# A change to a kernel

A Trainium2 kernel in raw Bass. Each change is traced through the code before it is run; then its result is given, and at the end why.

## The inputs

From the reference program:

~~~python
D_MODEL = 1024
BATCH = 1
SEQ = 512
DEPTH = 1
HG_HEADS = 4
HG_DK = 128
HG_DV = 128
HG_K = HG_HEADS * HG_DK
HG_V = HG_HEADS * HG_DV
HG_CHUNK = 64
NSA_HEADS = 8
NSA_KV = 2
NSA_DH = 64
NSA_HPG = NSA_HEADS // NSA_KV
NSA_Q = NSA_HEADS * NSA_DH
NSA_KVW = NSA_KV * NSA_DH
CMP_BLOCK = 32
CMP_STRIDE = 16
CMP_HID = 128
SEL_BLOCK = 64
SEL_TOPK = 8
WINDOW = 512
Q_BLOCK = 128
FORCE_BONUS = 1000.0
REL_BUCKETS = 32
REL_MAX_DIST = 1024
D_FF = 4 * D_MODEL
EPS = 1e-6
NEG_BIG = -1e30
_SPLITS = (HG_K, HG_K, HG_V, HG_V, NSA_Q, NSA_KVW, NSA_KVW, NSA_KVW, NSA_KVW, NSA_KVW, NSA_KVW, 3 * NSA_HEADS, D_MODEL, D_MODEL)
IN_COLS = sum(_SPLITS)
kernel_name = "hybrid_hgrn2_nsa_block"
_drawn_inputs = setup_inputs
def setup_inputs(seed: int = 0) -> dict:
    key = jax.random.key(seed)
    ks = jax.random.split(key, 17)
    f32 = jnp.float32
    def nrm(k, shape, scale):
        return jax.random.normal(k, shape, f32) * scale
    def gain(k, shape):
        return 1.0 + 0.02 * jax.random.normal(k, shape, f32)
    return {
        "x": nrm(ks[0], (BATCH, SEQ, D_MODEL), 1.0),
        "rel_bias": nrm(ks[1], (REL_BUCKETS, NSA_HEADS), 0.5),
        "hg_lb_logits": nrm(ks[2], (DEPTH, HG_K), 0.5),
        "norm_mix": gain(ks[3], (DEPTH, D_MODEL)),
        "w_in": nrm(ks[4], (DEPTH, D_MODEL, IN_COLS), D_MODEL ** -0.5),
        "hg_out_gain": gain(ks[5], (DEPTH, HG_DV)),
        "nsa_qk_gain": gain(ks[6], (DEPTH, 4, NSA_DH)),
        "cmp_pos": nrm(ks[7], (DEPTH, 2, CMP_BLOCK, NSA_DH), 0.02),
        "cmp_w1": nrm(ks[8], (DEPTH, 2, CMP_BLOCK * NSA_DH, CMP_HID), (CMP_BLOCK * NSA_DH) ** -0.5),
        "cmp_b1": nrm(ks[9], (DEPTH, 2, CMP_HID), 0.01),
        "cmp_w2": nrm(ks[10], (DEPTH, 2, CMP_HID, NSA_DH), CMP_HID ** -0.5),
        "w_branch_a": nrm(ks[11], (DEPTH, HG_V, D_MODEL), HG_V ** -0.5),
        "w_branch_b": nrm(ks[12], (DEPTH, NSA_Q, D_MODEL), NSA_Q ** -0.5),
        "w_out": nrm(ks[13], (DEPTH, D_MODEL, D_MODEL), D_MODEL ** -0.5),
        "norm_mlp": gain(ks[14], (DEPTH, D_MODEL)),
        "w_up": nrm(ks[15], (DEPTH, D_MODEL, D_FF), D_MODEL ** -0.5),
        "w_down": nrm(ks[16], (DEPTH, D_FF, D_MODEL), 0.5 * D_FF ** -0.5),
    }
def setup_inputs(seed=0):
    import zlib
    import numpy as np
    out = dict(_drawn_inputs(seed))
    spreads = {}
    factors = {'norm_mix': 3.583,
     'hg_out_gain': 7.643,
     'nsa_qk_gain': 8.0,
     'cmp_pos': 35.0,
     'cmp_b1': 57.837,
     'norm_mlp': 15.783,
     'rel_bias': 5.58}
    for name, (base, spread) in spreads.items():
        noise = np.random.default_rng([zlib.crc32(name.encode()), seed]).standard_normal(out[name].shape)
        drawn = base * np.exp(spread * noise) if base else spread * noise
        out[name] = jnp.asarray(drawn.astype(out[name].dtype))
    for name, factor in factors.items():
        out[name] = (out[name] * factor).astype(out[name].dtype)
    return out
~~~

## The kernel

This version passes the check below. Parts that the changes do not touch are left out, as marked.

~~~python
from contextlib import ExitStack
import numpy as np
import concourse.bass as bass
from concourse import mybir
F32 = mybir.dt.float32
F32R = mybir.dt.float32r
U8 = mybir.dt.uint8
ACT = mybir.ActivationFunctionType
ALU = mybir.AluOpType
AX_X = mybir.AxisListType.X
P = 128
D = 1024
S = 512
KT = D // P
ST = S // P
HG = 4
NH = 8
DH = 64
NCMP = 31
FF = 4096
EPS = 1e-6
BIG = 1e30
CW = 1024
NRAW = 4
NSPLIT = 2
# ... lines 26 to 29 left out
CHUNKS = [f"{a}{h}" for h in range(HG) for a in "fq"] + [f"i{c}" for c in range(4)]
CHUNKS += ["kc", "vc", "ks", "kw", "nq0", "nq1", "nq2", "nq3", "m0", "m1", "m2"]
CHUNKS += ["g0", "c00", "g1", "c01", "g2", "c10", "g3", "c11"]
# ... lines 33 to 44 stand in the diff
LAG = 3
VALUES = LAG + 2
GB_AFTER = {3: "gb2", 8: "gb3", 12: "gb4", 20: "gb5", 28: "gb6", 33: "gb7"}
# ... lines 48 to 53 left out
def build_block(nc, xT, w, oh, masks, ident_in, small_in, w2, rel, scratch, skewed, out):
    with ExitStack() as ctx:
        base = (nc.sbuf_base + 31) // 32 * 32
        def at(name, kb, shape, dt=F32):
            return nc.alloc_sbuf_tensor_at(name, shape, dt, offset=base + int(kb * 1024))
        def sem(name):
            return ctx.enter_context(nc.semaphore(name))
        ones = at("ones", 0, [P, P])
        pair_ones = at("pair_ones", 0.5, [P, P])
        ident = at("ident", 1, [P, P])
        mask = at("mask", 1.5, [P, 6 * 256], U8)
        mask_f = at("mask_f", 190.5, [P, 5 * 16 + 32])
        small = at("small", 3.75, [P, 128])
# ... lines 67 to 69 left out
        eps = small[:, 64:65]
# ... lines 71 to 73 left out
        wraw = at("wraw", 36.5, [P, NRAW, CW])
        wsp = at("wsp", 52.5, [P, 2, NSPLIT, CW], F32R)
        whi, wlo = wsp[:, 0], wsp[:, 1]
# ... lines 77 to 97 left out
        rstd = at("rstd", 184.5, [P, 2, S])
        tmp = at("tmp", 188.5, [P, S])
# ... lines 100 to 109 left out
        bias = at("bias", 100.5, [P, NH, S])
# ... lines 111 to 114 left out
        p_ring = [at(f"p_ring{n}", kb, [P, 2, S]) for n, kb in enumerate((136.5, 140.5, 132.5))]
        p_last = [at("p_last0", 202.5, [P, S]), at("p_last1", 1.5, [P, S])]
        obhi = at("obhi", 84.5, [P, 4, S], F32R)
        vc = at("vc", 176.5, [P, 2, DH])
# ... lines 119 to 131 stand in the diff
        mins = small[:, 80:88].rearrange("p (r g) -> p r g", r=4)
        mc, sumc, okc = (cst[:, n:n + 8] for n in (112, 120, 128))
        wcs = [cst[:, 136:144], small[:, 96:104]]
# ... lines 135 to 142 left out
        hraw = at("hraw", 178.5, [P, 256])
        kcn = at("kcn", 4.25, [P, 32])
# ... lines 145 to 151 stand in the diff
        w1_in = [sem(f"w1_in{n}") for n in range(4)]
        w1_hi, w1_lo, w2_hi = sem("w1_hi"), sem("w1_lo"), sem("w2_hi")
# ... lines 154 to 163 left out
        free = [sem("bank0_read"), sem("bank1_read")]
        stat_in = sem("stat_in")
        stat_out = sem("stat_out")
        pair_read = sem("pair_read")
        rs_ready = sem("rs_ready")
        rs_used = sem("rs_used")
        act_step = sem("act_step")
        dve_step = sem("dve_step")
# ... lines 172 to 205 left out
        pv_done = [sem("pv_done0"), sem("pv_done1")]
        p_exp, w_ready, ob_hi, ob_lo = (sem(n) for n in ("p_exp", "w_ready", "ob_hi", "ob_lo"))
# ... lines 208 to 214 stand in the diff
                          "ga3"]
        users += ["ga4", "ga5", "ga6", "ga7", "gb0", "gb1"]
# ... lines 217 to 223 left out
        U0 = len(users)
# ... lines 225 to 244 left out
        cv_kept_at = [None, gates[1][:, 5, :], gates[1][:, 6, :], gates[1][:, 7, :]]
        def x_part(a, b):
# ... lines 247 to 252 stand in the diff
            def load(c, slot):
                sp.dma_start(wraw[:, slot, :], w[c]).then_inc(w_landed[slot], 16)
            load(0, 0)
            for n, (a, b) in enumerate(X_PARTS):
                sp.dma_start(x0[:, a:b, :], x_part(a, b)).then_inc(x_in[n], 16)
            for n in range(4):
                q = slice(256 * n, 256 * n + 256)
                sp.dma_start(wraw[:, 1, q], w1_quarter(n)).then_inc(w1_in[n], 16)
            for c in range(2, FIRST):
                if c >= NRAW:
                    sp.wait_ge(w_split, c - NRAW + 1)
                load(c, c % NRAW)
                if c == 2:
# ... lines 266 to 275 stand in the diff
                pool.tensor_scalar(whi[:, two, :], wraw[:, raw, :], 1.0, 0.0, ALU.mult, ALU.add).then_inc(w_hi, 1)
                pool.wait_ge(w_hi, c + 1)
                pool.tensor_tensor(wlo[:, two, :], wraw[:, raw, :], whi[:, two, :].bitcast(F32),
                                   ALU.subtract).then_inc(w_split, 1)
            def split_straight(c):
                pool.wait_ge(w_landed[c % NRAW], 16 * (c // NRAW + (c % NRAW != 1)))
                if c >= NSPLIT:
                    pool.wait_ge(w_used, c - NSPLIT + 1)
                split(c, c % NRAW, c % NSPLIT)
            pool.wait_ge(w_landed[0], 16)
            for half in range(2):
                c = slice(512 * half, 512 * half + 512)
                pool.tensor_scalar(whi[:, 0, c], wraw[:, 0, c], 1.0, 0.0, ALU.mult, ALU.add).then_inc(
                    half_split, 1)
                pool.wait_ge(half_split, 2 * half + 1)
                pool.tensor_tensor(wlo[:, 0, c], wraw[:, 0, c], whi[:, 0, c].bitcast(F32), ALU.subtract).then_inc(
# ... lines 292 to 304 left out
            pool.sem_inc(w_hi, 1)
            pool.tensor_tensor(wlo[:, 0, :], wraw[:, 2, :], whi[:, 0, :].bitcast(F32), ALU.subtract).then_inc(w_split, 1)
            for c in range(3, AT["gb2"] + 1):
                split_straight(c)
            def scale(t):
# ... lines 310 to 313 left out
                for g in range(2):
                    p_ = p_tile(t, g, n)
                    c = 3 * (4 * g + i) + 1 + b
                    pool.tensor_scalar(p_, p_, rinv[:, t % 4, g:g + 1], gate3[:, qb, c:c + 1], ALU.mult, ALU.mult
                                       ).then_inc(p_scaled[g], 1)
            for t in range(NT + 2):
                if t < NT:
# ... lines 321 to 335 stand in the diff
                c = AT[name]
                pe.wait_ge(w_split, c + 1)
                return whi[:, c % NSPLIT, :], wlo[:, c % NSPLIT, :]
            def claim(name):
                n = USE[name]
                if n >= 2:
                    pe.wait_ge(free[n % 2], n // 2)
                return bank[n % 2]
            def three(out_, wh, wl, mh, ml, first, last):
                pe.matmul(out_, wh, mh, start=first, stop=False)
                pe.matmul(out_, wh, ml, start=False, stop=False)
                return pe.matmul(out_, wl, mh, start=False, stop=last)
            def project(name, hi=None, lo=None, each_k=None):
                hi = hhi if hi is None else hi
                lo = hlo if lo is None else lo
                wh, wl = take(name)
# ... lines 352 to 364 left out
            def stat_pair(a, b):
# ... lines 366 to 368 left out
                for n in range(2):
                    for g in range(2):
                        rows = slice(64 * (g ^ n), 64 * (g ^ n) + 64)
# ... lines 372 to 374 left out
            def first_projection(n, each_k):
                if n < 2:
                    wh, wl = whi[:, n, :], wlo[:, n, :]
                else:
                    wh, wl = take(CHUNKS[n])
# ... lines 380 to 414 left out
            def token_major(names, tiles, cols):
                k = 0
                for name, nk in zip(names, tiles):
                    wh, wl = take(name)
# ... lines 419 to 661 left out
            def c_values(k):
# ... lines 663 to 666 left out
                for i in range(4):
                    rows = slice(32 * i, 32 * i + 32)
# ... lines 669 to 698 left out
            def part_of_gb7(k0, k1):
                wh, wl = take("gb7")
# ... lines 701 to 725 left out
            for n in range(KT):
                wh, wl = take(f"ab{n}")
                for j, (hi, lo) in enumerate(((oahi, oalo), (obhi, oblo))):
                    if n == 0 and j == 1:
                        pe.wait_ge(ob_lo, ST)
# ... lines 731 to 735 left out
                    for k in range(4):
                        c = slice((4 * j + k) * P, (4 * j + k + 1) * P)
                        last = three(to[:], wh[:, c], wl[:, c], hi[:, k, :], lo[:, k, :], k == 0, k == 3)
                last.then_inc(w_used, 1)
            def mix_split(k):
# ... lines 741 to 786 stand in the diff
            act.preload_act_table_set("natural_log_exp_and_others")
            steps = [0]
            def link(ins):
                steps[0] += 1
                ins.then_inc(act_step, 1)
                act.wait_ge(act_step, steps[0])
            rs = [0]
            outs = [0]
            def inverse_rms(name, dim, n=S):
                outs[0] += 1
                act.wait_ge(stat_out, outs[0])
                to = rstd[:, rs[0] % 2, 0:n] if name != "stat_x" else rx[:]
                source = bank_of(name) if name != "stat_x" else bank[5]
# ... lines 800 to 857 left out
            def blocks(j, part, halves=(0, 1)):
                source = (kc_raw, vc_raw)[j][:] if part == 0 else raw_lo[:, j, :].bitcast(F32)
# ... lines 860 to 889 left out
            for j in range(4):
                rows, c = slice(32 * j, 32 * j + 32), slice(32 * j, 32 * j + 32)
# ... lines 892 to 967 left out
            def inverse_rms_of_two():
# ... lines 969 to 973 left out
                for n in range(2):
                    rows = slice(64 * n, 64 * n + 64)
# ... lines 976 to 1042 left out
            for a, b in X_PARTS:
                act.dma_start(x2[:, a:b, :], x_part(a, b)).then_inc(x_again, 16)
            for name in ("gb6", "gb7"):
                act.wait_ge(free[USE[name] % 2], USE[name] // 2 + 1)
            def mix_high(n):
                act.wait_ge(mix_f, n + 1)
                act.activation(hhi[:, n, :], bank[2 + 2 * n % 4][:], ACT.Copy).then_inc(mix_hi, 1)
# ... lines 1050 to 1057 left out
            for n in range(KT):
                act.wait_ge(x2_ready, n + 1)
                act.activation(ghi[:, n, :], x2[:, n, :], ACT.Copy, scale=g_mlp[:, n:n + 1]).then_inc(h_hi, 1)
# ... lines 1061 to 1085 stand in the diff
            def link(ins):
                steps[0] += 1
                ins.then_inc(dve_step, 1)
                dve.wait_ge(dve_step, steps[0])
            def leave(ins, name):
                ins.then_inc(free[USE[name] % 2], 1)
            dve.memset(ones[:], 1.0).then_inc(set_up, 1)
# ... lines 1093 to 1369 left out
            def shift(t, g):
# ... lines 1371 to 1375 left out
                dve.tensor_tensor_reduce(
                    out=p_tile(t, g, n), in0=score_bank(t, g)[:, 0:n], in1=bias[:, 4 * g + gi // 2, S - n:S],
                    scale=1.0, scalar=3.0e38, op0=ALU.add, op1=ALU.min, accum_out=mins[:, t % 4, g:g + 1]
# ... lines 1379 to 1428 left out
            for n in range(KT):
# ... lines 1430 to 1435 left out
                dve.tensor_tensor(y_a[:], y_a[:], gates[1][:, n, :], ALU.add).then_inc(mix_f, 1)
                mix_low(n)
            dve.wait_ge(x_again, 16 * len(X_PARTS))
            def g_low(n):
                dve.wait_ge(h_hi, n + 1)
                dve.scalar_tensor_tensor(glo[:, n, :], x2[:, n, :], g_mlp[:, n:n + 1], ghi[:, n, :].bitcast(F32),
                                         ALU.mult, ALU.subtract).then_inc(g_lo, 1)
            for n in range(KT):
                dve.wait_ge(w_used, AT[f"wo{n}"] + 1)
                link(dve.tensor_tensor(x2[:, n, :], x2[:, n, :], bank_of(f"wo{n}")[:], ALU.add))
                dve.sem_inc(x2_ready, 1)
# ... lines 1447 to 1449 left out
                if n == 0:
                    link(dve.tensor_copy(tmp[:], sq[:, 0, :]))
# ... lines 1452 to 1488 stand in the diff
    df = np.maximum(d, 1).astype(np.float32)
    large = 16 + (np.log(df / np.float32(16)) / np.float32(np.log(64.0)) * np.float32(16)).astype(np.int32)
    bucket = np.where(d < 16, d, np.minimum(large, 31))
    oh = np.zeros((33, TW), np.float32)
# ... lines 1493 to 1502 left out
def lay_out(inputs):
# ... lines 1504 to 1506 left out
    hq, hf_, hi, hg, nq, kc, vc, ks, vs, kw, vw, ng, ga, gb = (
        w_in[:, offs[n]:offs[n + 1]] for n in range(14))
    def tiles(m):
        return m.reshape(-1, P, m.shape[1]).transpose(1, 0, 2).reshape(P, -1)
# ... lines 1511 to 1527 left out
        for half in range(2):
# ... lines 1529 to 1531 left out
    for n in range(KT):
        c = slice(n * P, n * P + P)
        w[AT[f"ga{n}"]] = tiles(ga[:, c])
        w[AT[f"gb{n}"]] = tiles(gb[:, c])
        w[AT[f"ab{n}"], :, 0:512] = tiles(wa[:, c])
        w[AT[f"ab{n}"], :, 512:1024] = tiles(wb[pairs][:, c])
# ... lines 1538 to 1552 stand in the diff
    gqk = inputs["nsa_qk_gain"][0]
    pos = inputs["cmp_pos"][0].reshape(2, 16, 2, 64).transpose(2, 3, 0, 1).reshape(P, 32)
# ... lines 1555 to 1568 left out
def kernel(**inputs):
# ... lines 1570 to 1572 left out
    arrays = {f"in_{n}": np.ascontiguousarray(a) for n, a in lay_out(
        {n: np.asarray(a) for n, a in inputs.items()}).items()}
    aps = {n[3:]: nc.dram_tensor(n, a.shape, mybir.dt.from_np(a.dtype), kind="ExternalInput").ap()
# ... lines 1576 to 1582 stand in the diff
~~~

## The check

Each version is built for the chip and then run in the instruction-level simulator with its race detector on. The run must end, and the outputs must be finite and agree with the reference within bounds. A version can fail by a data race, a semaphore race, a deadlock, NaN or inf, wrong values, a read of memory that it has not written, or a refusal by the build. The simulator fills memory that was never written with NaN and refuses most reads of bytes that still belong to an earlier tile. The race detector takes semaphore waits and drains, with what follows from them, as order. Queue order serves between TensorE's matmuls and transposes, except in the row-tile case below; on another engine it does not order a compute instruction's write after an earlier compute instruction's read, whatever the distance. It also counts as data races, when nothing orders them, two engines on one PSUM bank and 32-partition quadrant, reads included; two matmuls from different row tiles of one tiling mode into one bank and quadrant; and two Pool instructions in which different Q7 cores both read or both write the same 16 partitions, the cores being counted from each operand's start partition. A wait on an engine's compute instruction covers its earlier compute instructions. Most reads of SBUF or PSUM bytes last written under another tensor's name are refused, padding included.

## Change 1, to the kernel above

~~~diff
--- before.py
+++ after.py
@@ -33,12 +33,21 @@
 CHUNKS += [f"{a}{n}" for a in ("ga", "gb") for n in range(KT)]
 CHUNKS += [f"ab{n}" for n in range(KT)] + [f"wo{n}" for n in range(KT)]
 N_STRAIGHT = len(CHUNKS)
-HALVES = 2
-UP_T = FF // P // HALVES
-N_CHUNKS = N_STRAIGHT + HALVES * (UP_T + KT * UP_T // KT)
+QUARTERS = 4
+UP_T = FF // P // QUARTERS
+PAIRS = UP_T // 2
+N_CHUNKS = N_STRAIGHT + QUARTERS * 2 * UP_T
 AT = {name: n for n, name in enumerate(CHUNKS)}
-FIRST = N_CHUNKS % 4 + 4
-POOL_FIRST = N_CHUNKS % 4 + 48
+FIRST = N_STRAIGHT % 4 + 4
+FORMS = ["u11", "u12", "u22", "s1", "s3", "s2", "s4"]
+PRODUCTS = [("s1", "t1", "c"), ("u11", "b11", "a"), ("s3", "t3", "b"), ("s4", "b22", "c"), ("s2", "t2", "b"),
+            ("u12", "b21", "a"), ("u22", "t4", "b")]
+SPLITS = [part for _, part, _ in PRODUCTS]
+PLAIN = [part for part in SPLITS if part[0] == "b"]
+SUMS = [part for part in SPLITS if part[0] == "t"]
+RAW_PARTS = ["b12", "b11", "b22", "b21"]
+STEPS = UP_T + 2 * len(SPLITS)
+POOL_HI = 4
 SMALL = 55
 N_CONSTS = 5
 NT = 32
@@ -119,13 +128,21 @@
         pc = [at("pc0", 177, [P, 256]), at("pc1", 202.5, [P, 256])]
         pcT = [at("pcT0", 128.5, [P, S]), at("pcT1", 130.5, [P, S])]
         x2 = at("x2", 100.5, [P, KT, S])
-        uhi = at("uhi", 116.5, [P, UP_T, S], F32R)
-        ulo = at("ulo", 148.5, [P, UP_T, S], F32R)
+        wsp2 = at("wsp2", 4.5, [P, 2, NSPLIT, CW], F32R)
+        wraw2 = at("wraw2", 20.5, [P, 4, CW])
+        fhi = at("fhi", 116.5, [P, PAIRS, 7, 256], F32R)
+        flo = at("flo", 144.5, [P, PAIRS, 7, 256], F32R)
+        t_sum = at("t_sum", 172.5, [P, 2, CW])
+        r_ring = at("r_ring", 180.5, [P, 2, S])
+        s24 = at("s24", 184.5, [P, S])
+        ue = at("ue", 1.5, [P, S])
+        sum1, sum5, sum7, sum67, sum21 = (at(f"sum{n}", 186.5 + 4 * k, [P, 2, S])
+                                          for k, n in enumerate((1, 5, 7, 67, 21)))
+        fin = at("fin", 68.5, [P, 8, S])
+        xt = at("xt", 84.5, [P, 2, S])
+        r2 = small[:, 68:72]
         ghi = at("ghi", 68.5, [P, KT, S], F32R)
         glo = at("glo", 84.5, [P, KT, S], F32R)
-        r_ring = at("r_ring", 4.5, [P, 2, S])
-        u_ring = at("u_ring", 8.5, [P, 2, S])
-        t_ring = at("t_ring", 12.5, [P, 2, S])
         gate3 = cst[:, 0:96].rearrange("p (t c) -> p t c", t=ST)
         sums = cst[:, 96:104].rearrange("p (r g) -> p r g", r=4)
         rinv = cst[:, 104:112].rearrange("p (r g) -> p r g", r=4)
@@ -145,7 +162,6 @@
         bank = [ctx.enter_context(nc.psum_tensor(f"bank{n}", [P, 512], F32)) for n in range(8)]
         w_landed = [sem(f"w_landed{n}") for n in range(NRAW)]
         w_split = sem("w_split")
-        w_open = sem("w_open")
         w_hi = sem("w_hi")
         w_used = sem("w_used")
         x_in = [sem(f"x_in{n}") for n in range(len(X_PARTS))]
@@ -208,7 +224,17 @@
         gate_sig = sem("gate_sig")
         mix_f, mix_hi, mix_lo = sem("mix_f"), sem("mix_hi"), sem("mix_lo")
         x2_ready, x2_sq, sq_sum = sem("x2_ready"), sem("x2_sq"), sem("sq_sum")
-        relu_d, u_t, u_f, u_hi, u_lo = (sem(n) for n in ("relu_d", "u_t", "u_f", "u_hi", "u_lo"))
+        m_landed = [sem(f"m_landed{n}") for n in range(8)]
+        up_low, plain_low, sum_low = sem("up_low"), sem("plain_low"), sem("sum_low")
+        split_hi, pool_hi = sem("split_hi"), sem("pool_hi")
+        pool_sums, dve_sums = sem("pool_sums"), sem("dve_sums")
+        relu_d, u_done, s_made = sem("relu_d"), sem("u_done"), sem("s_made")
+        form_hi, form_low = sem("form_hi"), sem("form_low")
+        a_read, b_read, c_read, tot_read = sem("a_read"), sem("b_read"), sem("c_read"), sem("tot_read")
+        m_stat, m_rs = sem("m_stat"), sem("m_rs")
+        sums_final = sem("sums_final")
+        x_turned, xt_kept, xt_added = sem("x_turned"), sem("xt_kept"), sem("xt_added")
+        first_half_out = sem("first_half_out")
         y_ready, y_out = sem("y_ready"), sem("y_out")
         users = ["f2", "q2", "f3", "q3"]
         users = users + ["kc", "vc", "ks", "kw", "nq0", "nq1", "nq2", "nq3", "st_q2", "st_q3", "g0", "g1", "g2", "cmp_k", "g3", "st_kc", "ga0", "cmp_v", "ga1", "ga2",
@@ -247,6 +273,41 @@
             return bass.AP(tensor=xT.tensor, offset=a * P * S, ap=[[(b - a) * S, P], [S, b - a], [1, S]])
         def w1_quarter(n):
             return bass.AP(tensor=w.tensor, offset=P * CW + n * P * 256, ap=[[256, P], [1, 256]])
+        def step_of(q, part, half):
+            return STEPS * q + UP_T + 2 * SPLITS.index(part) + half
+        def used(n):
+            return N_STRAIGHT + n + 1
+        def split_slot(n):
+            s = n % 4
+            if s < 2:
+                return wsp[:, 0, (N_STRAIGHT + s) % NSPLIT, :], wsp[:, 1, (N_STRAIGHT + s) % NSPLIT, :]
+            return wsp2[:, 0, s - 2, :], wsp2[:, 1, s - 2, :]
+        def slot_free(n):
+            return N_STRAIGHT + n - NSPLIT + 1 if n < 2 else N_STRAIGHT if n < 4 else used(n - 4)
+        def m_raw(s):
+            return wraw[:, (N_STRAIGHT + s) % NRAW, :] if s < 4 else wraw2[:, s - 4, :]
+        def part_raw(part, half):
+            return m_raw(2 * RAW_PARTS.index(part) + half)
+        def up_in(q, t):
+            return m_landed[t], 16 * (2 * q + 1)
+        def part_in(q, part, half):
+            return m_landed[2 * RAW_PARTS.index(part) + half], 16 * (2 * q + 2)
+        def sum_at(part, half):
+            return part_raw("b12", half) if part == "t3" else t_sum[:, half, :]
+        def pool_sum(q, part, half):
+            return 4 * q + 2 * ("t1", "t3").index(part) + half + 1
+        def dve_sum(q, part, half):
+            return 4 * q + 2 * ("t2", "t4").index(part) + half + 1
+        def plain_count(q, part, half):
+            return 2 * len(PLAIN) * q + 2 * PLAIN.index(part) + half + 1
+        def sum_count(q, part, half):
+            return 2 * len(SUMS) * q + 2 * SUMS.index(part) + half + 1
+        def z_bank(t):
+            return bank[t % 4]
+        acc = {"a": (bank[4], bank[5]), "b": (bank[2], bank[3]), "c": (bank[6], bank[7])}
+        def forms(tile, pair, first, n):
+            k = FORMS.index(first)
+            return tile[:, pair, k:k + n, :].rearrange("p f t -> p (f t)")
         block = ctx.enter_context(nc.Block())
         @block.sync
         def _(sp):
@@ -266,10 +327,36 @@
                     for dst, src in ((relx[0:32, :], rel), (ohs[:], oh),
                                      (ident[:], ident_in), (cst[:, 144:336], w2), (mask_f[:], masks)):
                         sp.dma_start(dst, src).then_inc(consts_in, 16)
-            with sp.Fori(0, (N_CHUNKS - FIRST) // 4) as i:
+            with sp.Fori(0, (N_STRAIGHT - FIRST) // 4) as i:
                 for j in range(4):
                     sp.wait_ge(w_split, 4 * i + (FIRST + j - NRAW + 1))
                     load(4 * i + (FIRST + j), (FIRST + j) % NRAW)
+            def load_up(q, t):
+                if q == 0 and t < 4:
+                    sp.wait_ge(w_split, N_STRAIGHT + t - NRAW + 1)
+                elif q == 0:
+                    sp.wait_ge(w_used, N_STRAIGHT)
+                else:
+                    part, half = RAW_PARTS[t // 2], t % 2
+                    if part == "b12":
+                        sp.wait_ge(sum_low, sum_count(q - 1, "t3", half))
+                    else:
+                        sp.wait_ge(plain_low, plain_count(q - 1, part, half))
+                    if part in ("b22", "b21"):
+                        sp.wait_ge(dve_sums, dve_sum(q - 1, {"b22": "t2", "b21": "t4"}[part], half))
+                sp.dma_start(m_raw(t), w[N_STRAIGHT + 2 * UP_T * q + t]).then_inc(m_landed[t], 16)
+            def load_part(q, s):
+                sp.wait_ge(up_low, UP_T * q + s + 1)
+                sp.dma_start(m_raw(s), w[N_STRAIGHT + 2 * UP_T * q + UP_T + s]).then_inc(m_landed[s], 16)
+            for q in range(QUARTERS):
+                for t in range(UP_T):
+                    load_up(q, t)
+                for s in range(UP_T):
+                    load_part(q, s)
+            for n, (t, h) in enumerate(((2, 1), (3, 1), (0, 1), (1, 1), (0, 0), (1, 0), (2, 0), (3, 0))):
+                sp.wait_ge(y_ready, n + 1)
+                sp.dma_start(out[t, h], fin[:, n, :]).then_inc(y_out, 16)
+            sp.wait_ge(y_out, 16 * 8)
         @block.gpsimd
         def _(pool):
             def split(c, raw, two):
@@ -321,15 +408,58 @@
                     scale(t)
                 if t in GB_AFTER:
                     split_straight(AT[GB_AFTER[t]] + 1)
-            for c in range(AT["gb7"] + 2, POOL_FIRST):
+            for c in range(AT["gb7"] + 2, N_STRAIGHT):
                 split_straight(c)
-            with pool.Fori(0, (N_CHUNKS - POOL_FIRST) // 4) as i:
-                for j in range(4):
-                    c = POOL_FIRST + j
-                    pool.wait_ge(w_landed[c % NRAW], 16 * i + 16 * (c // NRAW + (c % NRAW != 1)))
-                    pool.wait_ge(w_used, 4 * i + (c - NSPLIT + 1))
-                    pool.sem_inc(w_open, 1)
-                    split(4 * i + c, c % NRAW, c % NSPLIT)
+            def split_up(q, t):
+                n = STEPS * q + t
+                hi, lo = split_slot(n)
+                if q == 0 and t < POOL_HI:
+                    pool.wait_ge(*up_in(q, t))
+                    pool.wait_ge(w_used, slot_free(n))
+                    pool.tensor_scalar(hi, m_raw(t), 1.0, 0.0, ALU.mult, ALU.add).then_inc(pool_hi, 1)
+                    pool.wait_ge(pool_hi, t + 1)
+                else:
+                    pool.wait_ge(split_hi, n + 1 - POOL_HI)
+                pool.tensor_tensor(lo, m_raw(t), hi.bitcast(F32), ALU.subtract).then_inc(up_low, 1)
+            def first_sum(q, half):
+                pool.wait_ge(*part_in(q, "b12", half))
+                pool.wait_ge(*part_in(q, "b11", half))
+                if q:
+                    pool.wait_ge(sum_low, sum_count(q - 1, "t4", half))
+                pool.tensor_tensor(sum_at("t1", half), part_raw("b12", half), part_raw("b11", half), ALU.subtract
+                                   ).then_inc(pool_sums, 1)
+            def third_sum(q, half):
+                pool.wait_ge(*part_in(q, "b22", half))
+                pool.wait_ge(pool_sums, pool_sum(q, "t1", half))
+                pool.tensor_tensor(sum_at("t3", half), part_raw("b22", half), part_raw("b12", half), ALU.subtract
+                                   ).then_inc(pool_sums, 1)
+            def split_plain(q, part, half):
+                n = step_of(q, part, half)
+                hi, lo = split_slot(n)
+                pool.wait_ge(split_hi, n + 1 - POOL_HI)
+                pool.tensor_tensor(lo, part_raw(part, half), hi.bitcast(F32), ALU.subtract).then_inc(plain_low, 1)
+            def end_sums():
+                pool.wait_ge(a_read, QUARTERS)
+                for i in range(2):
+                    pool.tensor_tensor(sum21[:, i, :], sum21[:, i, :], sum1[:, i, :], ALU.add).then_inc(sums_final, 1)
+                for i in range(2):
+                    pool.tensor_tensor(sum5[:, i, :], sum5[:, i, :], sum1[:, i, :], ALU.add).then_inc(sums_final, 1)
+                pool.wait_ge(b_read, 3 * (QUARTERS - 1) + 1)
+                for i in range(2):
+                    pool.tensor_tensor(sum7[:, i, :], sum1[:, i, :], sum7[:, i, :], ALU.subtract
+                                       ).then_inc(sums_final, 1)
+            for q in range(QUARTERS):
+                for t in range(UP_T):
+                    split_up(q, t)
+                    if t in (5, 6):
+                        first_sum(q, t - 5)
+                for half in range(2):
+                    third_sum(q, half)
+                for part in PLAIN:
+                    if q == QUARTERS - 1 and part == "b21":
+                        end_sums()
+                    for half in range(2):
+                        split_plain(q, part, half)
         @block.tensor
         def _(pe):
             def take(name):
@@ -741,46 +871,98 @@
                 pe.wait_ge(mix_lo, k + 1)
             for n in range(KT):
                 project(f"wo{n}", each_k=mix_split if n == 0 else None)
-            def up_tile(c, r, i):
-                slot, b = c % NSPLIT, r % 2
-                pe.wait_ge(w_split, 4 * i + (c + 1))
-                pe.wait_ge(free[b], 2 * i + r // 2)
+            def up_tile(q, t):
+                n, pair = STEPS * q + t, PAIRS * q + t // 2
+                hi, lo = split_slot(n)
+                pe.wait_ge(up_low, UP_T * q + t + 1)
+                if q == 0 and t < 2:
+                    pe.wait_ge(free[t], (U0 + 1 - t) // 2)
+                if t == 2 and q:
+                    pe.wait_ge(b_read, 3 * q)
+                if t in (4, 6):
+                    pe.wait_ge(form_low, 4 * (pair - 2) + 4)
                 for k in range(KT):
-                    if c == N_STRAIGHT:
+                    if n == 0:
                         pe.wait_ge(g_lo, k + 1)
                     cols = slice(k * P, k * P + P)
-                    last = three(bank[b][:], whi[:, slot, cols], wlo[:, slot, cols], ghi[:, k, :], glo[:, k, :],
-                                 k == 0, k == KT - 1)
+                    last = three(z_bank(t)[:], hi[:, cols], lo[:, cols], ghi[:, k, :], glo[:, k, :], k == 0,
+                                 k == KT - 1)
                 last.then_inc(w_used, 1)
-            for half in range(HALVES):
-                c0 = N_STRAIGHT + half * 2 * UP_T
-                r0 = U0 + half * (UP_T + KT)
-                peeled = 4 if half == 0 else 0
-                for j in range(peeled):
-                    up_tile(c0 + j, r0 + j, 0)
-                    if j == 0:
-                        pe.wait_ge(stat_in, 13)
-                        pe.matmul(bank[2][:], ones[:], tmp[:], start=True, stop=True).then_inc(stat_out, 1)
-                with pe.Fori(0, (UP_T - peeled) // 4) as i:
-                    for j in range(4):
-                        up_tile(c0 + peeled + j, r0 + peeled + j, i)
-                c0 += UP_T
-                r0 += UP_T
-                with pe.Fori(0, KT // 2) as i:
-                    for j in range(2):
-                        b = (r0 + j) % 2
-                        pe.wait_ge(free[b], i + (r0 + j) // 2)
-                        for part in range(2):
-                            slot = (c0 + 2 * j + part) % NSPLIT
-                            pe.wait_ge(w_split, 4 * i + (c0 + 2 * j + part + 1))
-                            for k in range(8):
-                                kk = 8 * part + k
-                                if j == 0:
-                                    pe.wait_ge(u_lo, half * UP_T + kk + 1)
-                                c = slice(k * P, k * P + P)
-                                last = three(bank[b][:], whi[:, slot, c], wlo[:, slot, c], uhi[:, kk, :],
-                                             ulo[:, kk, :], kk == 0, kk == 15)
-                            last.then_inc(w_used, 1)
+            def mlp_stat():
+                pe.wait_ge(sq_sum, KT)
+                for t in range(ST):
+                    last = pe.matmul(bank[4][:, 2 * t:2 * t + 2], tmp[:, t * P:t * P + P], ones[:, 0:2],
+                                     start=True, stop=True)
+                last.then_inc(m_stat, 1)
+            def pair_of_tiles(q, form, part, pair, i, to, start):
+                f_ = FORMS.index(form)
+                wh, wl = split_slot(step_of(q, part, pair // 2))
+                c = slice(pair % 2 * 512, pair % 2 * 512 + 512)
+                rows = slice(i * P, i * P + P)
+                uh, ul = fhi[:, pair, f_, rows], flo[:, pair, f_, rows]
+                pe.matmul(to, uh, wh[:, c], start=start, stop=False, skip_group_check=True)
+                pe.matmul(to, uh, wl[:, c], start=False, stop=False, skip_group_check=True)
+                return pe.matmul(to, ul, wh[:, c], start=False, stop=pair == PAIRS - 1, skip_group_check=True)
+            def part_split(q, part, half):
+                if part in PLAIN:
+                    pe.wait_ge(plain_low, plain_count(q, part, half))
+                else:
+                    pe.wait_ge(sum_low, sum_count(q, part, half))
+            def product(q, form, part, to, start):
+                for half in range(2):
+                    part_split(q, part, half)
+                    for pair in (2 * half, 2 * half + 1):
+                        if part == "t1":
+                            pe.wait_ge(form_low, 4 * (PAIRS * q + pair) + 2)
+                        for i in range(2):
+                            last = pair_of_tiles(q, form, part, pair, i, acc[to][i][:], start and pair == 0)
+                    last.then_inc(w_used, 1)
+            def turn_x(tiles, h):
+                for n, t in enumerate(tiles):
+                    for k in range(4):
+                        last = pe.transpose(bank[n][:, k * P:k * P + P], x2[:, 4 * h + k, t * P:t * P + P], ident[:])
+                last.then_inc(x_turned, 1)
+            for q in range(QUARTERS):
+                end = q == QUARTERS - 1
+                for t in range(UP_T):
+                    up_tile(q, t)
+                    if q == 0 and t == 0:
+                        mlp_stat()
+                if q:
+                    pe.wait_ge(tot_read, q)
+                product(q, "s1", "t1", "c", q == 0)
+                if end:
+                    pe.wait_ge(form_low, 16 * q + 12)
+                    turn_x((0, 1), 0)
+                if q == 0:
+                    pe.wait_ge(m_rs, 1)
+                product(q, "u11", "b11", "a", q == 0)
+                pe.wait_ge(form_low, 16 * q + 16)
+                product(q, "s3", "t3", "b", True)
+                if end:
+                    pe.wait_ge(xt_kept, 2)
+                    turn_x((2, 3), 0)
+                pe.wait_ge(c_read, q + 1)
+                product(q, "s4", "b22", "c", False)
+                if end:
+                    pe.wait_ge(xt_added, 2)
+                    turn_x((2, 3), 1)
+                pe.wait_ge(b_read, 3 * q + 1)
+                product(q, "s2", "t2", "b", False)
+                if end:
+                    pe.wait_ge(xt_added, 4)
+                    turn_x((0, 1), 1)
+                pe.wait_ge(a_read, q + 1)
+                product(q, "u12", "b21", "a", False)
+                pe.wait_ge(b_read, 3 * q + 2)
+                if not end:
+                    product(q, "u22", "t4", "b", False)
+            for half in range(2):
+                part_split(QUARTERS - 1, "t4", half)
+            for i in range(2):
+                for pair in range(PAIRS):
+                    last = pair_of_tiles(QUARTERS - 1, "u22", "t4", pair, i, acc["b"][i][:], False)
+                last.then_inc(first_half_out, 1)
         @block.scalar
         def _(act):
             act.dma_start(small[:, 0:SMALL], small_in).then_inc(small_landed, 16)
@@ -1061,25 +1243,62 @@
                 if n >= 2:
                     act.wait_ge(sq_sum, n - 1)
                 act.activation(sq[:, n % 2, :], x2[:, n, :], ACT.Square).then_inc(x2_sq, 1)
-            outs[0] += 1
-            act.wait_ge(stat_out, outs[0])
-            link(act.activation(rstd[:, 0, :], bank[2][:], ACT.Ln, scale=1.0 / D, bias=eps))
-            act.activation(rstd[:, 0, :], rstd[:, 0, :], ACT.Exp, scale=-1.0).then_inc(rs_ready, 1)
-            for half in range(HALVES):
-                c0 = N_STRAIGHT + half * 2 * UP_T
-                r0 = U0 + half * (UP_T + KT)
-                t0 = half * UP_T
-                with act.Fori(0, UP_T // 4) as i:
-                    for j in range(4):
-                        b, s = (r0 + j) % 2, j % 2
-                        act.wait_ge(w_used, 4 * i + (c0 + j + 1))
-                        act.activation(r_ring[:, s, :], bank[b][:], ACT.Relu).then_inc(relu_d, 1)
-                        act.wait_ge(u_f, 4 * i + (t0 + j + 1))
-                        act.activation(uhi[:, 4 * i + j, :], u_ring[:, s, :], ACT.Copy).then_inc(u_hi, 1)
-            for n in range(KT):
-                act.wait_ge(y_ready, n + 1)
-                act.dma_start(out[n], x2[:, n, :]).then_inc(y_out, 16)
-            act.wait_ge(y_out, 16 * KT)
+            def split_high(n):
+                q, m = divmod(n, STEPS)
+                if q == QUARTERS:
+                    return
+                if m < UP_T:
+                    act.wait_ge(*up_in(q, m))
+                    source = m_raw(m)
+                else:
+                    part, half = SPLITS[(m - UP_T) // 2], m % 2
+                    if part in PLAIN:
+                        act.wait_ge(*part_in(q, part, half))
+                        source = part_raw(part, half)
+                    elif part in ("t1", "t3"):
+                        act.wait_ge(pool_sums, pool_sum(q, part, half))
+                        source = sum_at(part, half)
+                    else:
+                        act.wait_ge(dve_sums, dve_sum(q, part, half))
+                        source = sum_at(part, half)
+                act.wait_ge(w_used, slot_free(n))
+                act.activation(split_slot(n)[0], source, ACT.Copy).then_inc(split_hi, 1)
+            def relu(q, t):
+                g = UP_T * q + t
+                act.wait_ge(w_used, used(STEPS * q + t))
+                if g == 0:
+                    act.wait_ge(sq_sum, KT)
+                if g >= 2:
+                    act.wait_ge(u_done, g - 1)
+                act.activation(r_ring[:, t % 2, :], z_bank(t)[:], ACT.Relu).then_inc(relu_d, 1)
+            def high_of_even(q, t):
+                act.wait_ge(u_done, UP_T * q + t + 1)
+                act.activation(forms(fhi, t // 2, "u11", 1), ue[:, 0:256], ACT.Copy).then_inc(form_hi, 1)
+            def high_of_odd(q, t):
+                pair = PAIRS * q + t // 2
+                act.wait_ge(s_made, 2 * pair + 1)
+                act.activation(forms(fhi, t // 2, "s1", 2), z_bank(t - 1)[:], ACT.Copy).then_inc(form_hi, 1)
+                act.wait_ge(s_made, 2 * pair + 2)
+                act.activation(forms(fhi, t // 2, "u12", 2), z_bank(t)[:], ACT.Copy).then_inc(form_hi, 1)
+                act.activation(forms(fhi, t // 2, "s2", 2), s24[:], ACT.Copy).then_inc(form_hi, 1)
+            for q in range(QUARTERS):
+                for t in range(UP_T):
+                    relu(q, t)
+                    split_high(STEPS * q + t + 4)
+                    if t % 2 == 0:
+                        high_of_even(q, t)
+                    else:
+                        high_of_odd(q, t)
+                    if q == 0 and t == 0:
+                        act.wait_ge(m_stat, 1)
+                        link(act.activation(r2, bank[4][:, 0:2 * ST:2], ACT.Ln, scale=1.0 / D, bias=eps))
+                        act.activation(r2, r2, ACT.Exp, scale=-1.0).then_inc(m_rs, 1)
+                for m in range(UP_T, STEPS):
+                    split_high(STEPS * q + m + 4)
+                    if q == QUARTERS - 1 and m == UP_T + 2:
+                        act.wait_ge(x_turned, 1)
+                        for i in range(2):
+                            act.activation(xt[:, i, :], bank[i][:], ACT.Copy).then_inc(xt_kept, 1)
         @block.vector
         def _(dve):
             steps = [0]
@@ -1452,37 +1671,113 @@
                 else:
                     link(dve.tensor_tensor(tmp[:], tmp[:], sq[:, n % 2, :], ALU.add))
                 dve.sem_inc(sq_sum, 1)
-            dve.sem_inc(stat_in, 1)
-            dve.wait_ge(rs_ready, 13)
-            for half in range(HALVES):
-                c0 = N_STRAIGHT + half * 2 * UP_T
-                r0 = U0 + half * (UP_T + KT)
-                t0 = half * UP_T
-                with dve.Fori(0, UP_T // 4) as i:
-                    for j in range(4):
-                        b, s = (r0 + j) % 2, j % 2
-                        dve.wait_ge(relu_d, 4 * i + (t0 + j + 1))
-                        dve.tensor_tensor(t_ring[:, s, :], bank[b][:], rstd[:, 0, :], ALU.mult).then_inc(u_t, 1)
-                        dve.wait_ge(u_t, 4 * i + (t0 + j + 1))
-                        dve.tensor_tensor(u_ring[:, s, :], t_ring[:, s, :], r_ring[:, s, :], ALU.mult).then_inc(u_f, 1)
-                        dve.wait_ge(u_hi, 4 * i + (t0 + j + 1))
-                        dve.sem_inc(free[b], 1)
-                        dve.tensor_tensor(ulo[:, 4 * i + j, :], u_ring[:, s, :], uhi[:, 4 * i + j, :].bitcast(F32),
-                                          ALU.subtract).then_inc(u_lo, 1)
-                c0 += UP_T
-                r0 += UP_T
-                with dve.Fori(0, KT // 2) as i:
-                    for j in range(2):
-                        b = (r0 + j) % 2
-                        dve.wait_ge(w_used, 4 * i + (c0 + 2 * j + 2))
-                        if half == 0:
-                            dve.tensor_tensor(x2[:, 2 * i + j, :], x2[:, 2 * i + j, :], bank[b][:], ALU.add
-                                              ).then_inc(free[b], 1)
-                        else:
-                            dve.tensor_tensor(x2[:, 2 * i + j, :], x2[:, 2 * i + j, :], bank[b][:], ALU.add
-                                              ).then_inc(y_ready, 1)
-                            dve.wait_ge(y_ready, 2 * i + (j + 1))
-                            dve.sem_inc(free[b], 1)
+            def even_tile(q, t):
+                g, z = UP_T * q + t, z_bank(t)
+                first = 4 * (PAIRS * q + t // 2)
+                dve.wait_ge(relu_d, g + 1)
+                dve.tensor_tensor(ue[:], z[:], r_ring[:, t % 2, :], ALU.mult).then_inc(u_done, 1)
+                dve.wait_ge(u_done, g + 1)
+                dve.tensor_tensor(z[:, 256:512], ue[:, 0:256], ue[:, 256:512], ALU.subtract)
+                dve.wait_ge(form_hi, first + 1)
+                dve.tensor_tensor(forms(flo, t // 2, "u11", 1), ue[:, 0:256],
+                                  forms(fhi, t // 2, "u11", 1).bitcast(F32), ALU.subtract).then_inc(form_low, 1)
+            def odd_tile(q, t):
+                g, ze, zo = UP_T * q + t, z_bank(t - 1), z_bank(t)
+                pair = PAIRS * q + t // 2
+                dve.wait_ge(relu_d, g + 1)
+                dve.tensor_tensor(zo[:], zo[:], r_ring[:, t % 2, :], ALU.mult).then_inc(u_done, 1)
+                dve.wait_ge(u_done, g + 1)
+                link(dve.tensor_tensor(ze[:, 0:256], zo[:, 256:512], ue[:, 256:512], ALU.add))
+                dve.tensor_tensor(s24[:, 0:256], ze[:, 0:256], ue[:, 0:256], ALU.subtract).then_inc(s_made, 1)
+                dve.wait_ge(s_made, 2 * pair + 1)
+                dve.tensor_tensor(s24[:, 256:512], zo[:, 0:256], s24[:, 0:256], ALU.subtract).then_inc(s_made, 1)
+                for n, (first, source) in enumerate((("s1", ze), ("u12", zo), ("s2", s24))):
+                    dve.wait_ge(form_hi, 4 * pair + 2 + n)
+                    dve.tensor_tensor(forms(flo, t // 2, first, 2), source[:],
+                                      forms(fhi, t // 2, first, 2).bitcast(F32), ALU.subtract).then_inc(form_low, 1)
+            def low_of_sum(q, part, half):
+                n = step_of(q, part, half)
+                hi, lo = split_slot(n)
+                dve.wait_ge(split_hi, n + 1 - POOL_HI)
+                dve.tensor_tensor(lo, sum_at(part, half), hi.bitcast(F32), ALU.subtract).then_inc(sum_low, 1)
+            def second_sum(q, half):
+                dve.wait_ge(*part_in(q, "b22", half))
+                dve.wait_ge(sum_low, sum_count(q, "t1", half))
+                dve.tensor_tensor(sum_at("t2", half), part_raw("b22", half), t_sum[:, half, :], ALU.subtract
+                                  ).then_inc(dve_sums, 1)
+            def fourth_sum(q, half):
+                dve.wait_ge(*part_in(q, "b21", half))
+                dve.wait_ge(sum_low, sum_count(q, "t2", half))
+                dve.tensor_tensor(sum_at("t4", half), part_raw("b21", half), t_sum[:, half, :], ALU.subtract
+                                  ).then_inc(dve_sums, 1)
+            def keep(q, part, to, total, done):
+                dve.wait_ge(w_used, used(step_of(q, part, 1)))
+                for i in range(2):
+                    if q == 0:
+                        last = dve.tensor_copy(total[:, i, :], acc[to][i][:])
+                    else:
+                        last = dve.tensor_tensor(total[:, i, :], total[:, i, :], acc[to][i][:], ALU.add)
+                last.then_inc(done, 1)
+            def take_off(q):
+                for total, to in ((sum5, "c"), (sum1, "a")):
+                    for i in range(2):
+                        last = dve.tensor_tensor(total[:, i, :], total[:, i, :], acc[to][i][:], ALU.subtract)
+                last.then_inc(tot_read, 1)
+            def x_added(total, r0, final, turned):
+                dve.wait_ge(sums_final, final)
+                dve.wait_ge(x_turned, turned)
+                for i in range(2):
+                    dve.scalar_tensor_tensor(total[:, i, :], total[:, i, :], r2[:, r0 + i:r0 + i + 1], bank[i][:],
+                                             ALU.mult, ALU.add).then_inc(xt_added, 1)
+            def result(n, total, r0, i, rest):
+                dve.scalar_tensor_tensor(fin[:, n, :], total, r2[:, r0 + i:r0 + i + 1], rest[:, i, :],
+                                         ALU.mult, ALU.add).then_inc(y_ready, 1)
+            for q in range(QUARTERS):
+                end = q == QUARTERS - 1
+                for t in range(UP_T):
+                    (odd_tile if t % 2 else even_tile)(q, t)
+                    if t == 1 and q:
+                        take_off(q)
+                    if t in (5, 6):
+                        low_of_sum(q, "t1", t - 5)
+                for half in range(2):
+                    low_of_sum(q, "t3", half)
+                keep(q, "t1", "c", sum5, c_read)
+                for half in range(2):
+                    second_sum(q, half)
+                keep(q, "b11", "a", sum1, a_read)
+                low_of_sum(q, "t2", 0)
+                keep(q, "t3", "b", sum7, b_read)
+                low_of_sum(q, "t2", 1)
+                for half in range(2):
+                    fourth_sum(q, half)
+                if end:
+                    dve.wait_ge(m_rs, 1)
+                    x_added(sum21, 2, 2, 2)
+                    x_added(sum5, 2, 4, 3)
+                    dve.wait_ge(w_used, used(step_of(q, "b22", 1)))
+                    dve.wait_ge(sums_final, 6)
+                    for i in range(2):
+                        link(dve.tensor_tensor(sum7[:, i, :], sum7[:, i, :], acc["c"][i][:], ALU.add))
+                low_of_sum(q, "t4", 0)
+                keep(q, "t2", "b", sum67, b_read)
+                low_of_sum(q, "t4", 1)
+                if not end:
+                    keep(q, "t4", "b", sum21, b_read)
+            x_added(sum7, 0, 6, 4)
+            dve.wait_ge(b_read, 3 * QUARTERS - 1)
+            dve.wait_ge(xt_added, 6)
+            for i in range(2):
+                result(i, sum67[:, i, :], 2, i, sum5)
+            for i in range(2):
+                result(2 + i, sum67[:, i, :], 0, i, sum7)
+            dve.wait_ge(w_used, used(step_of(QUARTERS - 1, "b21", 1)))
+            dve.wait_ge(xt_kept, 2)
+            for i in range(2):
+                result(4 + i, acc["a"][i][:], 0, i, xt)
+            for i in range(2):
+                dve.wait_ge(first_half_out, i + 1)
+                result(6 + i, acc["b"][i][:], 2, i, sum21)
 def make_oh():
     dist = 511 - np.arange(TW)
     d = np.maximum(dist, 0)
@@ -1538,15 +1833,16 @@
         w[AT[f"wo{n}"]] = tiles(wo[:, c])
     up, down = inputs["w_up"][0], inputs["w_down"][0]
     at = N_STRAIGHT
-    for half in range(HALVES):
-        for n in range(UP_T):
-            c = (half * UP_T + n) * P
+    for q in range(QUARTERS):
+        for t in range(UP_T):
+            c = (UP_T * q + t) * P
             w[at] = tiles(up[:, c:c + P])
             at += 1
-        for n in range(KT):
-            for part in range(2):
-                r = (half * UP_T + 8 * part) * P
-                w[at] = tiles(down[r:r + 1024, n * P:n * P + P])
+        for part in RAW_PARTS:
+            odd, cols = int(part[1]) - 1, slice(512 * (int(part[2]) - 1), 512 * int(part[2]))
+            for half in range(2):
+                rows = [(UP_T * q + 2 * pair + odd) * P for pair in (2 * half, 2 * half + 1)]
+                w[at] = np.concatenate([down[r:r + P, cols] for r in rows], 1)
                 at += 1
     w[1] = w[1].reshape(P, 4, 256).transpose(1, 0, 2).reshape(P, CW)
     xt = inputs["x"][0].T.reshape(KT, P, S)
@@ -1576,7 +1872,7 @@
            for n, a in arrays.items()}
     scratch = nc.dram_tensor("bias_lines", (NH, TW), F32, kind="Internal").ap()
     skewed = nc.dram_tensor("bias_skewed", (NH, P, S), F32, kind="Internal").ap()
-    out = nc.dram_tensor("out", (KT, P, S), F32, kind="ExternalOutput").ap()
+    out = nc.dram_tensor("out", (ST, 2, P, 512), F32, kind="ExternalOutput").ap()
     build_block(nc, scratch=scratch, skewed=skewed, out=out, **aps)
     r = run_bass_kernel_spmd(nc, [arrays], core_ids=[0])
-    return r.results[0]["out"].reshape(1, D, S).transpose(0, 2, 1)
+    return r.results[0]["out"].reshape(1, ST, 2, P, 512).transpose(0, 1, 3, 2, 4).reshape(1, S, D)
~~~

### Trace

1. Hunks in order.
 - Constants: the MLP goes from `HALVES` to `QUARTERS = 4`; `UP_T` 8, `PAIRS` 4, `STEPS` 22; `FIRST` from `N_STRAIGHT`.
 - Buffers: `uhi`, `ulo` and the rings go; `wsp2`, `wraw2`, `fhi`, `flo`, `t_sum`, `r_ring`, `s24`, `ue`, five sums, `fin`, `xt`, `r2` come.
 - Semaphores: `w_open` and the `u_*` go; 30 are added.
 - Helpers: slot and count functions; `acc` on banks 2-7.
 - SP: raw loads, output DMAs. Pool: low parts, sums t1 and t3, end sums.
 - PE: up tiles in banks 0-3, seven products, transposes of `x2`.
 - ACT: high parts, relu, `r2`, `xt`. DVE: forms, t2 and t4, running totals, results.
 - Layout and output shape follow.

2. Chunk count: 8+4+11+8+16+16 = 63, so `FIRST` = 63%4+4 = 7, and (63-7)//4 = 14 trips load chunks 7 to 62. The old value was 127%4+4 = 7. Pool splits gb7+2 = 48 to 62 straight. `load_up(0,t)` for t<4 reuses the slot of chunk 59+t and waits `w_split` 60+t, which is that chunk's count.

3. Space in KiB: `wsp2` 4.5-20.5, `wraw2` 20.5-36.5, then `wraw` at 36.5. `fhi` is 4*7*256*4 = 28 KiB, 116.5-144.5; `flo` to 172.5; `t_sum` to 180.5; `r_ring` to 184.5; `s24` to 186.5; sums 186.5-206.5. `ue` 1.5-3.5 stays below `small` at 3.75. Shown earlier top was 204.5. `nc.sbuf_base` is unseen, so no total forms.

4. Does new data overwrite live old data? `tmp` (188.5) lies in `sum1`; `sum1` is first written after `used(step_of(0,"b11",1))`, and `mlp_stat` precedes that on PE. `wsp2` and `wraw2` wait `w_used` 63, the end of the wo projections. `ue`, `r_ring` and later writes follow `act.wait_ge(sq_sum, KT)`. Pool's `t_sum` follows `split_up(0,5)`, which needs `split_hi`, after that same wait. The owners of 4.5-36.5 are in left-out lines.

5. Slots: n=0 uses wsp slot 1 and waits `w_used` 62 (chunk 61); n=1 uses slot 0 and waits 63; n=2,3 wait 63; n>=4 wait `used(n-4)`. ACT issues `split_high` for n=4..25 in the first quarter, sequentially, so `split_hi` reaches n-3 for step n, which is `n + 1 - POOL_HI`. PE raises `w_used` once per up tile and twice per product, in `SPLITS` order. Counts agree.

6. Raw reload: do all readers finish? b12 becomes t3 in place after `pool_sums`; its next load waits `sum_low` of t3. b11 waits `plain_low`, later on Pool than `first_sum`. b22 and b21 also wait `dve_sums`. Part loads wait `up_low`, itself after the high copy. One DMA is in flight per `m_landed`, values 16(2q+1) and 16(2q+2). Closed.

7. Forms, pair 0. `ue` = z*relu(z); then `dve.wait_ge(u_done, g + 1)` orders the overwrite of z[256:512]. That write carries no increment: can ACT read it early? ACT reads the bank after `s_made` 1, from a later DVE instruction, and a wait covers earlier ones. `ze[0:256]` is linked, s24 halves are separated by `s_made`. Next `ue` write (t=2): ACT's read preceded `form_hi`, already waited; DVE's own reads are covered by later DVE waits. `s24` is rewritten after `form_hi` 4 and the next `u_done`.

8. Bank conflicts. While ACT reads ze, DVE reads zo; DVE reads ze only after `form_hi` +2, zo after +3, when ACT is on SBUF `s24`. PE reuses banks 0,1 at t=4 after `form_low` 4*(pair-2)+4, which is all of the pair two back. At q>0, t=0 follows `form_low` 16(q-1)+16; t=2 waits `b_read` 3q. First use waits `free[t]` at (U0+1-t)//2, the number of users of that parity. Every DVE operation has one PSUM tensor, within the limit that the Trainium skill's page on PSUM states.

9. Products. `form_low` gets four per pair: u11, s1/s3, u12/u22, s2/s4. t1 waits +2 per pair, t3 onward waits 16q+16. `acc` a and c start only at q=0, so they accumulate across quarters; `mlp_stat`'s bank 4 is released by `m_rs` before b11 starts there. Does the running bank double count? `take_off` subtracts the old contents from `sum5` and `sum1`, then `keep` adds the bank with the new P5 or P1: net sum of P1, P5. PE waits `tot_read` before adding.

10. Algebra: s1=A21+A22, s2=s1-A11, s3=A11-A21, s4=A12-s2; t1=B12-B11, t2=B22-t1, t3=B22-B12, t4=B21-t2 (sign reversed, hence added). Bank b gives P7, then P6+P7, then with -P4. Final a = P1+P2 = C11. `sum21`+`sum1`+last bank b = C21. `sum5`+`sum1`+`sum67` = C22. `sum7` = P1-P7 plus bank c (P5+P3), plus `sum67` = C12. Layout rows use even or odd tiles by `part[1]`, columns by `part[2]`. The square of relu scales with 1/mean square, which Exp of -Ln gives, per token as a scalar.

11. Deadlock, first quarter. ACT t=4 needs t1 half 0: Pool has it after `split_up(5)`, which needs `split_hi` 2 from ACT t=1. ACT t=5 needs half 1, after `split_up(6)`, `split_hi` 3 from t=2. DVE takes low t1 at t=5,6, after ACT t=4,5. ACT split 12 needs `used(8)`, t1's first half, whose lows DVE has given. Split 16 needs DVE's t2, after `keep` of t1; low t2 half 0 needs `used(12)`, whose t3 lows are earlier on DVE. Split 20 needs `used(16)`. Split 22 needs q1's load, after `sum_low` of t3, and `used(18)`; PE's wait there is `a_read`. No cycle.

12. Last quarter. ACT makes `xt` at m=10 after split b22 half 0, which needs `used(10)`; PE's `x_turned` 1 precedes that. PE's next turn waits `xt_kept` 2. Pool's `end_sums` waits `a_read` 4 and `b_read` 10, both DVE `keep`s before `x_added`. PE's (2,3) h=1 turn waits `xt_added` 2; DVE gets there without Pool's b21 split. PE's (0,1) h=1 turn waits `xt_added` 4, and `x_turned` 4 serves `sum7`. Could `b_read` 11 be missed, since t4 is not kept? The end waits 3*4-1 = 11. Bank and r2 rows match: sum21, sum5 rows 2; sum7 rows 0; the output list (2,1),(3,1),(0,1),(1,1),(0,0),(1,0),(2,0),(3,0) matches `result` 0-7.

13. Ends: `fin` overlays `ghi`, `xt` overlays `glo`; PE's reads precede `x_turned`, on which both chains rest. `first_half_out` lets DVE read bank 2 while PE writes bank 3. Self-updates of sums are separated by DVE waits (`link`, `xt_added` 6, `sums_final` 6).

14. No fault is found. The riskiest access is the uncounted write of z[256:512], closed by the later `s_made` wait; space near the top and the left-out overlaps remain unresolved. The forecast is a pass.

Verdict before the run: it passes the check (chance of passing: 80 in 100).

### Result

The version passed the check. It also gave the right result on a Trainium2 chip.

## Why change 1 passed

A near version failed with a data race:

~~~text
PsumBankConflict: PSUM bank conflict (core 0): Activation READ(bank0) and the earlier DVE READ(bank0) both use PSUM bank 0, partitions 0-31, and nothing orders them: the earlier instruction is DVE instruction #475 and engine Activation is only synchronized with DVE instructions through #474.
Prior Instruction I-7620 : DVE TensorTensor wait:S[s_made]>=1 out=[dt.float32@s24_119_set:[[512, 128], [1, 256]]] in=[dt.float32@bank0_set:[[512, 128], [1, 256]], dt.float32@ue_120_set:[[512, 128], [1, 256]]] op=AluOpType.subtract  update:S[dve_step]++1
[cut]
~~~

From that version to this one:

~~~diff
--- before.py
+++ after.py
@@ -1279,6 +1279,6 @@
                 act.wait_ge(s_made, 2 * pair + 1)
                 act.activation(forms(fhi, t // 2, "s1", 2), z_bank(t - 1)[:], ACT.Copy).then_inc(form_hi, 1)
+                act.wait_ge(s_made, 2 * pair + 2)
                 act.activation(forms(fhi, t // 2, "u12", 2), z_bank(t)[:], ACT.Copy).then_inc(form_hi, 1)
-                act.wait_ge(s_made, 2 * pair + 2)
                 act.activation(forms(fhi, t // 2, "s2", 2), s24[:], ACT.Copy).then_inc(form_hi, 1)
             for q in range(QUARTERS):
@@ -1688,7 +1688,7 @@
                 dve.tensor_tensor(zo[:], zo[:], r_ring[:, t % 2, :], ALU.mult).then_inc(u_done, 1)
                 dve.wait_ge(u_done, g + 1)
-                dve.tensor_tensor(ze[:, 0:256], zo[:, 256:512], ue[:, 256:512], ALU.add).then_inc(s_made, 1)
+                link(dve.tensor_tensor(ze[:, 0:256], zo[:, 256:512], ue[:, 256:512], ALU.add))
+                dve.tensor_tensor(s24[:, 0:256], ze[:, 0:256], ue[:, 0:256], ALU.subtract).then_inc(s_made, 1)
                 dve.wait_ge(s_made, 2 * pair + 1)
-                link(dve.tensor_tensor(s24[:, 0:256], ze[:, 0:256], ue[:, 0:256], ALU.subtract))
                 dve.tensor_tensor(s24[:, 256:512], zo[:, 0:256], s24[:, 0:256], ALU.subtract).then_inc(s_made, 1)
                 for n, (first, source) in enumerate((("s1", ze), ("u12", zo), ("s2", s24))):
~~~

The easiest place to break is the PSUM sharing in `odd_tile` and `high_of_odd`. For pair 0, ACT copies `z_bank(t - 1)`, which is bank 0, and DVE builds half of `s24` from that bank.

The deciding rule is in the check and on the Trainium skill's page "PSUM — Partial Sum Buffer": two engines may not use one bank and 32-partition quadrant at once, reads included.

The near version put the first `s_made` on the addition into `ze`, so ACT could start its copy. The next DVE instruction, `s24[:, 0:256]`, still read `ze`. The message names that pair: I-7620 reads bank0 with update `dve_step`, and ACT is synchronized only through #474, not #475.

Here `link` orders the addition before the subtraction, and the subtraction itself carries `.then_inc(s_made, 1)`. ACT's wait for `2 * pair + 1` therefore covers both accesses.

While ACT then reads `ze`, DVE reads `zo` for `s24[:, 256:512]`. The wait for `2 * pair + 2`, now ahead of the `u12` copy, keeps ACT off `zo` until that read completes. The near version lacked that order too: a likely second conflict, not run.

Later DVE reads of `ze` and `zo` wait on `form_hi`.

The trace in hindsight. Steps 7 and 8 together decided it: the linked addition, the `s_made` order and ACT on `ze` while DVE is on `zo`.

Step 8 is false in "DVE reads ze only after `form_hi` +2, zo after +3". DVE also reads `ze` in the `s24[:, 0:256]` subtraction, before `s_made` reaches `2 * pair + 1`. It reads `zo` for the addition and for `s24[:, 256:512]`, before `2 * pair + 2`. The first of these is the read in the message, so step 14 named a neighbouring risk, the write of `z[256:512]`.

Two smaller statements are also too broad. Step 8's "Every DVE operation has one PSUM tensor" is false of the addition, which reads `zo` and writes `ze`; the limit is one PSUM input, and that holds. Step 5's "twice per product" leaves out the last quarter's t4, which raises `first_half_out` in place of `w_used`.

The pass settles the doubts about space and left-out overlaps that steps 3, 4 and 14 left open.

To carry over. When a change lets ScalarE and VectorE share a PSUM bank and 32-partition quadrant, find the last VectorE access there that comes before ScalarE's, reads included, and check that a semaphore ScalarE waits on is raised by that instruction, by a later VectorE compute instruction, or, on any engine, behind a wait or drain that covers it.
